# A change to a kernel

A Trainium2 kernel in raw Bass. Each change is traced through the code before it is run; then its result is given, and at the end why.

## The inputs

From the reference program:

~~~python
D_MODEL = 1024
BATCH = 1
SEQ = 256
DEPTH = 2
HEAD_DIM = 64
GROUP_W = D_MODEL // 4
MIX_W = 4 * GROUP_W
DIFF_HEADS = GROUP_W // HEAD_DIM
DIFF_QK_DIM = HEAD_DIM // 2
CONV_W = GROUP_W
CONV_KERNEL = 31
GMLP_HEADS = GROUP_W // HEAD_DIM
GMLP_W = GROUP_W
CHUNK = 128
FOX_HEADS = GROUP_W // HEAD_DIM
FOX_W = GROUP_W
D_FF = ((8 * D_MODEL // 3 + 127) // 128) * 128
Q_BLOCK = 128
N_MOD = 9
EPS = 1e-6
NEG_INF = -1e30
DIFF_Q0 = 0
DIFF_K0 = DIFF_Q0 + DIFF_HEADS * 2 * DIFF_QK_DIM
DIFF_V0 = DIFF_K0 + DIFF_HEADS * 2 * DIFF_QK_DIM
CONV0 = DIFF_V0 + DIFF_HEADS * HEAD_DIM
GMLP0 = CONV0 + 2 * CONV_W
FOX_Q0 = GMLP0 + 2 * GMLP_W
FOX_K0 = FOX_Q0 + FOX_W
FOX_V0 = FOX_K0 + FOX_W
FOX_F0 = FOX_V0 + FOX_W
IN_COLS = FOX_F0 + FOX_HEADS
DIL_GROUPS = ((128, 1), (512, 4), (2048, 16))
HEADS_PER_DIL_GROUP = 4
N_HEADS_A = HEADS_PER_DIL_GROUP * len(DIL_GROUPS)
N_HEADS_B = 6
N_HEADS_C = 6
N_HEADS = N_HEADS_A + N_HEADS_B + N_HEADS_C
MIX_WIDTH = N_HEADS * HEAD_DIM
def setup_inputs(seed=0):
    out = dict(first_inputs(seed))
    for name, value in second_inputs(seed + 1).items():
        if name != "x":
            out[name + "_2"] = value
    return out
def setup_inputs(seed=0):
    import zlib
    import numpy as np
    out = dict(_drawn_inputs(seed))
    spreads = {}
    factors = {'diff_qk_g': 7.763,
     'diff_out_g': 5.028,
     'conv_b': 7.022,
     'conv_norm_g': 5.49,
     'conv_norm_b': 8.0,
     'gmlp_norm_g': 8.0,
     'gmlp_norm_b': 8.0,
     'gmlp_bs': 3.074,
     'fox_qk_g': 8.0}
    for name, (base, spread) in spreads.items():
        noise = np.random.default_rng([zlib.crc32(name.encode()), seed]).standard_normal(out[name].shape)
        drawn = base * np.exp(spread * noise) if base else spread * noise
        out[name] = jnp.asarray(drawn.astype(out[name].dtype))
    for name, factor in factors.items():
        out[name] = (out[name] * factor).astype(out[name].dtype)
    return out
~~~

## The kernel

This version passes the check below. Parts that the changes do not touch are left out, as marked.

~~~python
from contextlib import ExitStack
import math
import numpy as np
import concourse.bass as bass
from concourse import mybir
F32 = mybir.dt.float32
F32R = mybir.dt.float32r
ALU = mybir.AluOpType
ACT = mybir.ActivationFunctionType
AX = mybir.AxisListType
P = 128
D = 1024
S = 256
L = 2
KT = D // P
D_FF = ((8 * D // 3 + 127) // 128) * 128
FT = D_FF // P
PAIRS = D_FF // 256
EPS = 1e-6
NEG = -1e30
MOD_TILES = 9 * KT
ADA_COLS = 512
ADA_CHUNKS = 9 * D // ADA_COLS
ADA_FIRST = 2 * D // ADA_COLS
RING = 4
SCW = 384
CONV_K = 31
MIXW2 = 24 * 64
R_ADA_B, R_NORM_G, R_CONV_B, R_CONV_G, R_CONV_NB = 0, 72, 96, 98, 100
R_DQ, R_DK, R_FQ, R_FK, R_DO = 102, 103, 104, 105, 106
N_ROWS = 107
O_CW = 128
O_WST = O_CW + 64
O_BS = O_WST + 512
O_GG = O_BS + 256
O_LAM = O_GG + 512
O_WF = O_LAM + 128
O_FB = O_WF + 32
N_PAR = O_FB + 4
def constant_tables():
    at, parts = {}, []
    def put(name, a):
        at[name] = sum(p.shape[1] for p in parts)
        parts.append(np.asarray(a, np.float32).reshape(P, -1))
# ... lines 45 to 57 left out
        for half in (0, 8):
# ... lines 59 to 62 left out
    def by_query(seen):
        m = seen(np.arange(S)[:, None] - np.arange(S)[None, :])
        m = np.where(m, 0.0, NEG)
        return np.concatenate([m[:P, :P], m[P:, :]], axis=1)
# ... lines 67 to 71 left out
    before = (k < q).astype(np.float32)
    before = np.concatenate([before[:P, :], before[P:, P:]], axis=1)
# ... lines 74 to 81 left out
    put("lam_init", np.tile([[x, 1 - x] for x in init], (P, 1, 1)).reshape(P, 2 * L))
# ... lines 83 to 85 left out
    def __init__(self):
        self.totals, self.marks = {}, {}
ROTARY_LANES = [i + 8 if i < 8 else i - 8 if i < 16 else i for i in range(32)]
MIX_EARLY = (4, 5, 2, 3)
PARTS = ("pre", *(f"{block}{layer}" for block in ("one", "two") for layer in range(2)), "post")
class Engine:
    def __init__(self, e, own, plan, old):
        self.e, self.own, self.plan, self.old = e, own, plan, old
        self.part, self.layer, self.count = "pre", None, {}
    def layers(self, block):
        for layer in range(L):
            self._begin(f"{block}{layer}")
            self.layer = layer
            yield layer
        self.layer = None
        self._begin(PARTS[PARTS.index(self.part) + 1])
    def _begin(self, part):
        self._close()
        self.part, self.count = part, {}
    def _close(self):
        for k, v in self.count.items():
            self.plan.totals[k, self.part] = v
    def step(self, mark=None, sem=None, by=1):
        s = sem or self.own
        self.count[s.name] = self.count.get(s.name, 0) + by
        if mark:
            self.plan.marks[self.part, mark] = (s.name, self.part, self.count[s.name])
        return by
    def alias(self, mark, part, other):
        self.plan.marks[self.part, mark] = self.plan.marks[part, other]
    def _value(self, name, part, n):
        if not self.old.totals:
            return 1
        return sum(self.old.totals.get((name, q), 0) for q in PARTS[:PARTS.index(part)]) + n
    def at(self, mark=None):
        if mark is None:
            return self._value(self.own.name, self.part, self.count.get(self.own.name, 0))
        if not self.old.marks:
            return 1
        for part in PARTS[PARTS.index(self.part)::-1]:
            if (part, mark) in self.old.marks:
                return self._value(*self.old.marks[part, mark])
        raise KeyError(mark)
    def _chunks(self, phase, n, one, two):
        layer = self.layer or 0
        return n + (layer * one if phase in ONE else L * one + layer * two)
    def split_chunk(self, phase, i):
        return self._chunks(phase, SPLIT_START[phase] + i, SPLIT_CHUNKS["one"], SPLIT_CHUNKS["two"])
    def freed(self, phase, i, before=False):
        return self._chunks(phase, (START[phase] + i) // RING + (1 if before else 2),
                            CHUNKS["one"] // RING, CHUNKS["two"] // RING)
    def arrived(self, phase, i):
        n = START[phase] + i
        y = 2 if phase in TWO else 0
        loads = n // RING + 1 + (y if phase in TWO and n >= START["y"] else 0)
        return 16 * self._chunks(phase, loads, CHUNKS["one"] // RING, CHUNKS["two"] // RING + y)
ONE = {"f1in": 2 * PAIRS, "f1out": 16, "z": 12, "o": 4, "f2in": 2 * PAIRS, "f2out": 16}
TWO = {"z2": 32, "y": 4, "wo": 4, "up": 16, "dn": 16}
CHUNKS = {"one": sum(ONE.values()), "two": sum(TWO.values())}
assert CHUNKS["one"] % RING == 0 and CHUNKS["two"] % RING == 0
START = {}
# ... lines 147 to 151 left out
FF_PARTS = ((0, 6), (6, 6), (12, 5), (17, 5))
DN_PARTS = ((0, 8), (8, 8), (16, 8), (24, 8))
assert sum(n for _, n in FF_PARTS) == FT
SPLIT_START, SPLIT_CHUNKS = {}, {}
# ... lines 156 to 162 left out
ADA_AT = {("f1in", p): 3 + p for p in range(1, 9)}
ADA_AT.update({("f1out", g): 12 + g for g in range(4)})
ADA_AT.update({("f2in", p): 15 + p for p in range(1, 7)})
def ada_chunk(phase, step, layer):
    c = ADA_AT.get((phase, step))
    if c is None or c >= ADA_CHUNKS and layer + 1 == L:
        return None
    return (layer, c) if c < ADA_CHUNKS else (layer + 1, c - ADA_CHUNKS)
ADA_BATCHES = ((4, 8), (12, 4), (16, 6))
def ada_place(c):
    return (c + ADA_CHUNKS if c < ADA_FIRST else c) - ADA_FIRST
def ada_column(c):
    return 4 * c if c >= ADA_FIRST else MOD_TILES + 4 * c
def ada_sums(layer, c):
    return {0: 0, 2: 1}[c] if layer == 0 and c < ADA_FIRST else ADA_CHUNKS * layer + c - 2
Z_UNITS = (("ca", (0, 1), 768, False), ("cg", (2, 3), 1024, False), ("dq", (4,), 0, False), ("dk", (5,), 256, False),
# ... lines 179 to 182 left out
ROTARY = Z2_ORDER[:10]
BEFORE_HEADS = 13
Z2_UNITS = tuple((i, (2 * p, 2 * p + 1) if p < 2 else (p + 2,), 256 * i, 12 <= i < 18) for p, i in enumerate(Z2_ORDER))
def between_heads():
    halves_ = iter([(p, half) for p in range(BEFORE_HEADS, 30) for half in range(2)])
    return [tuple(next(halves_) for _ in range(n)) for n in (3,) * 4 + (2,) * 7 + (1,) * 8]
Z2_BETWEEN = between_heads()
AFTER_F2, AFTER_DN = ("f1", "z2 0"), ("z2 1", "final")
def slot_of(phase, i):
    return (START[phase] + i) % RING
def split_slot(phase, i):
    return (SPLIT_START[phase] + i) % 2
def k_tiles(phase, i):
    if phase in ("f1out", "f2out"):
        return FF_PARTS[i % 4]
    if phase == "dn":
        return DN_PARTS[i % 4]
    if phase[0] == "z" and i < 4:
        return 4 * (i % 2), 4
    return 0, 8
def halves(phase, i):
    n = k_tiles(phase, i)[1]
    return (0, (n + 1) // 2), ((n + 1) // 2, n // 2)
def out_bank(g, c):
    return 2 - 2 * (g % 2) + c
class Head:
    def __init__(self, name, kind, maps, out_tile, half):
        self.name, self.kind, self.maps, self.out_tile, self.half = name, kind, maps, out_tile, half
HEADS_ONE = [Head(f"d{h}", "diff", [(4 * (h // 2) + 2 * (h % 2) + c, h // 2, h // 2, "causal") for c in range(2)],
                  h // 2, h % 2) for h in range(4)]
HEADS_ONE += [Head(f"x{h}", "fox", [(h, h // 2, h // 2, "causal")], h // 2, h % 2) for h in range(4)]
HEADS_TWO = [Head(f"a{j}", "soft", [(4 * g + j, (4 * g + j) // 2, (4 * g + j) // 2, f"window{g}") for g in range(3)],
# ... lines 215 to 219 left out
ARENA = 20480 + 2 * 6 * SCW
def lag(heads, j):
    return 1 if len(heads[j].maps) == 3 else 2
STEPS_AFTER = 3
SLOTS = 6
def place_heads(heads):
    n = {"two banks": 0, "four banks": 0, "stick banks": 0, "tp": 0, "pb": 0, "ps": 0}
    banks = {"two banks": (2, 3), "four banks": (2, 3, 0, 1), "stick banks": (2, 3, 4, 5), "pb": (4, 5)}
    last = {}
    def take(kind, size, frees):
        i = n[kind] % size
        n[kind] += 1
        if kind in banks:
            kind, i = "bank", banks[kind][i]
        before = last.get((kind, i))
        last[kind, i] = frees
        return i, before
# ... lines 237 to 252 left out
IN_NAMES = ["x", "c", "ada_w", "ada_b", "norm_g", "ffn1_w_in", "ffn1_w_out", "ffn2_w_in", "ffn2_w_out", "w_in",
# ... lines 254 to 256 left out
def build(nc, dram, out, at, old):
    plan = Plan()
    with ExitStack() as ctx:
        def sb(name, *shape, dtype=F32):
            return ctx.enter_context(nc.sbuf_tensor(name, [P, *shape], dtype))
        def sem(name):
            return ctx.enter_context(nc.semaphore(name))
        bank = ctx.enter_context(nc.psum_tensor("bank", [P, 8, 512], F32))
        ring = sb("ring", RING, 8, 256)
        w_hi, w_lo = sb("w_hi", 2, 8, 256, dtype=F32R), sb("w_lo", 2, 8, 256, dtype=F32R)
# ... lines 267 to 283 left out
        def rounded(name, start, *dims):
            assert start + int(np.prod(dims)) <= ARENA
            return nc.alloc_sbuf_tensor_at(name, [P, *dims], dtype=F32R, offset=arena_at + 4 * start)
        def view(start, *dims):
            n = int(np.prod(dims))
            assert start + n <= ARENA
            v = arena[:, start:start + n]
            names = " ".join(f"d{i}" for i in range(len(dims)))
            if len(dims) == 1:
                return v
            return v.rearrange(f"p ({names}) -> p {names}", **{f"d{i}": d for i, d in enumerate(dims[1:], 1)})
# ... lines 295 to 336 left out
        def tab(name, n=P, off=0):
            return const[:, at[name] + off:at[name] + off + n]
# ... lines 339 to 343 left out
        vector_done, pool_done = sem("vector_done"), sem("pool_done")
# ... lines 345 to 356 left out
        def done_by(mark):
            return {"turned": tensor_done, "arg": tensor_done, "out": tensor_done, "copied": scalar_done,
                    "max": vector_done, "sp": vector_done, "neg": vector_done}[mark.split()[0]]
# ... lines 360 to 367 left out
        def _(sp):
            eng = Engine(sp, weights_used, plan, old)
            sp.dma_start(x_rows,
                         dram["x"][0].rearrange("(t p) d -> p t d", p=P)).then_inc(x_in, 16)
            def ada_source(layer, c, k0=0, nk=KT):
                return dram["ada_w"][layer, k0 * P:(k0 + nk) * P, c * ADA_COLS:(c + 1) * ADA_COLS] \
                    .rearrange("(k p) n -> p k n", p=P)
            def ada_fill(layer, c):
                n = ada_sums(layer, c)
                if (layer, c) == (0, ADA_FIRST + 1):
                    sp.wait_ge(tensor_done, eng.at("first ada 1"))
                else:
                    sp.wait_ge(ada_summed, n - 1)
                sp.sem_inc(passed[2], 1)
                sp.dma_start(ada[:, c % 2], ada_source(layer, c)).then_inc(ada_in[c % 2], 16)
            def load(dst, src):
                sp.dma_start(dst, src).then_inc(rows_in, 16)
                n_rows[0] += 1
# ... lines 386 to 405 left out
            def fill(phase, i, nk, *sources):
                s = slot_of(phase, i)
                sp.wait_ge(weights_free[s], eng.freed(phase, i, before=True))
                sp.sem_inc(passed[2], 1)
                k = 0
                for src in sources:
                    n = src.shape[1]
                    assert k + n <= nk
                    sp.dma_start(ring[:, s, k:k + n, :], src).then_inc(weights_in[s], 16)
                    k += n
            def chunk(w, layer, k0, nk, col):
                return w[layer, k0 * P:(k0 + nk) * P, col:col + 256].rearrange("(k p) n -> p k n", p=P)
            def param_loads():
                def load(dst, src):
                    sp.dma_start(dst, src).then_inc(params_in, 16)
                    n_params[0] += 1
# ... lines 422 to 446 left out
            def ffn(s, w_in, w_out, layer):
# ... lines 448 to 458 left out
                    if of:
                        ada_fill(*of)
                for i in range(16):
                    of = ada_chunk(s + "out", i // 4, layer) if i % 4 == 0 else None
                    if of:
                        ada_fill(*of)
                    k0, nk = FF_PARTS[i % 4]
                    fill(s + "out", i, nk, chunk(w_out, layer, k0, nk, 256 * (i // 4)))
            for layer in eng.layers("one"):
                ffn("f1", dram["ffn1_w_in"], dram["ffn1_w_out"], layer)
                for _, chunks, col, _ in Z_UNITS:
                    for j, i in enumerate(chunks):
                        nk = 8 // len(chunks)
                        fill("z", i, nk, chunk(dram["w_in"], layer, nk * j, nk, col))
                for i in range(4):
                    fill("o", i, 8, chunk(dram["w_out"], layer, 0, 8, 256 * i))
                ffn("f2", dram["ffn2_w_in"], dram["ffn2_w_out"], layer)
            for layer in eng.layers("two"):
                for _, chunks, col, _ in Z2_UNITS:
                    for j, i in enumerate(chunks):
                        nk = 8 // len(chunks)
                        fill("z2", i, nk, chunk(dram["w_in_2"], layer, nk * j, nk, col))
                for i in range(4):
                    fill("y", i, 8, chunk(dram["w_out_a_2"], layer, 0, 2, 256 * i),
                         chunk(dram["w_out_b_2"], layer, 0, 3, 256 * i), chunk(dram["w_out_c_2"], layer, 0, 3, 256 * i))
                for i in range(4):
                    fill("wo", i, 8, chunk(dram["w_o_2"], layer, 0, 8, 256 * i))
                for i in range(16):
                    fill("up", i, 8, chunk(dram["w_up_2"], layer, 0, 8, 256 * i))
                for i in range(16):
                    k0, nk = DN_PARTS[i % 4]
                    fill("dn", i, nk, chunk(dram["w_down_2"], layer, k0, nk, 256 * (i // 4)))
            for t in range(2):
                for j in range(2):
                    sp.wait_ge(scalar_done, eng.at(f"result {t} {j}"))
                    sp.dma_start(out[0, t * P:(t + 1) * P, 512 * j:512 * (j + 1)],
                                 result_rows[:, t, 512 * j:512 * (j + 1)]).then_inc(stored, 16)
            sp.wait_ge(stored, 64)
        @block.gpsimd
        def _(pool):
            eng = Engine(pool, pool_done, plan, old)
            def split(phase, i):
                r, q = slot_of(phase, i), split_slot(phase, i)
                for half, done in enumerate((weights_split, weights_free[r])):
                    k0, n = halves(phase, i)[half]
                    ks = slice(half * 4, half * 4 + n)
                    pool.wait_ge(weights_rounded, eng.split_chunk(phase, i) * 2 + half + 1)
                    pool.tensor_tensor(w_lo[:, q, ks], ring[:, r, k0:k0 + n], w_hi[:, q, ks], ALU.subtract) \
                        .then_inc(done, 1)
            for layer in eng.layers("one"):
                for phase in ("f1in", "f1out", "z", "o", "f2in", "f2out"):
                    for i in range(ONE[phase]):
                        split(phase, i)
            for layer in eng.layers("two"):
                for phase in ("z2", "wo", "up", "dn"):
                    for i in range(TWO[phase]):
                        split(phase, i)
            eng._close()
        @block.tensor
        def _(pe):
            eng = Engine(pe, tensor_done, plan, old)
            mm = pe.matmul
            for slot in weights_free:
                pe.sem_inc(slot, 1)
            pe.sem_inc(weights_used, eng.step(None, weights_used, 4))
            def turn(dst, src, mark=None):
                n = src.shape[0]
                i = pe.transpose(dst, src, ident[0:n, 0:n])
                if mark:
                    i.then_inc(tensor_done, eng.step(mark))
            def terms(out, w, w_lo, x, x_lo, token_major, start, stop):
                for i, (a, b) in enumerate(((w, x), (w, x_lo), (w_lo, x))):
                    if token_major:
                        a, b = b, a
                    last = mm(out, a, b, start=start and i == 0, stop=stop and i == 2)
                return last
            def half_ready(phase, i, half):
                if half == 0:
                    pe.wait_ge(weights_split, eng.split_chunk(phase, i) + 1)
                else:
                    pe.wait_ge(weights_free[slot_of(phase, i)], eng.freed(phase, i))
            def product(phase, chunks, outs, token_major=False, free=(), first=None, part=(0, 1)):
                for by, mark in free:
                    pe.wait_ge(by, eng.at(mark))
                def cols(c):
                    return (slice(0, 256), slice(c * P, (c + 1) * P)) if token_major \
                        else (slice(c * P, (c + 1) * P), slice(0, S))
                for i in chunks:
                    q = split_slot(phase, i)
                    for half, (k0, n) in enumerate(halves(phase, i)):
                        if half not in part:
                            continue
                        half_ready(phase, i, half)
                        for k in range(n if first else 0):
                            kx, kw = k_tiles(phase, i)[0] + k0 + k, half * 4 + k
                            pe.wait_ge(scalar_done, eng.at(f"hi {first} {kx}"))
                            for c in range(2):
                                ws = cols(c)[0]
                                mm(outs[c], w_hi[:, q, kw, ws], hn[:, kx], start=kx == 0 and c == 0, stop=False)
                                mm(outs[c], w_lo[:, q, kw, ws], hn[:, kx], start=False, stop=False)
                            pe.wait_ge(vector_done, eng.at(f"split {first} {kx}"))
                            for c in range(2):
                                last = mm(outs[c], w_hi[:, q, kw, cols(c)[0]], hn_lo[:, kx],
                                          start=False, stop=kx == KT - 1 and c == 1)
                        for c, k in [] if first else [(c, k) for c in range(2) for k in range(n)]:
# ... lines 564 to 567 left out
                        last.then_inc(weights_used, eng.step(f"used {phase} {i}" if half else
                                                             f"half used {phase} {i}", weights_used))
            def out_product(phase, chunks, x, outs, done, free, last_x):
                total = sum(k_tiles(phase, i)[1] for i in chunks)
                for i in chunks:
# ... lines 573 to 575 left out
                    for half, (k0, n) in enumerate(halves(phase, i)):
                        half_ready(phase, i, half)
                        for c in range(2):
# ... lines 579 to 589 left out
                            elif half and i == chunks[-1]:
                                last.then_inc(tensor_done, eng.step(done))
            def mixed_product(i, ks=(), ready={}):
                q, outs = split_slot("o", i), [bank[:, 2 * (i % 2) + c, 0:S] for c in range(2)]
                ends = (1, 7) if i == 0 else (3, 7)
# ... lines 595 to 619 left out
            def merged_product(i):
                q, outs = split_slot("wo", i), [bank[:, 2 * (i % 2) + c, 0:S] for c in range(2)]
                for half in range(2):
                    half_ready("wo", i, half)
                    for ks in ((0, 1), (2, 3)) if i == 0 else ((0, 1, 2, 3),):
                        if i == 0:
                            pe.wait_ge(vector_done, eng.at("merged parts 3" if half and ks[0] else "merged parts 2"))
                        for c in range(2):
                            if i >= 2 and half == 0:
# ... lines 629 to 636 left out
            def norm_sum(n):
                pe.wait_ge(vector_done, eng.at(f"added {n} 5"))
                mm(norm_total, ones, square_sum[:], start=True, stop=False)
                for k in (6, 7):
                    pe.wait_ge(scalar_done, eng.at(f"square {n} {k}"))
                    last = mm(norm_total, ones, square[:, k % 2], start=False, stop=(k == 7))
                last.then_inc(tensor_done, eng.step(f"sum {n}"))
            def ada_reduce(layer, c):
                n, col = ada_sums(layer, c), ada_column(c)
                pe.wait_ge(ada_summed, n + 1)
                for j in range(4):
                    js = slice(j * P, (j + 1) * P)
                    last = mm(bank[:, 7, col + j:col + j + 1], ada_acc[:, n % 2, js], ones[:, 0:1], start=True, stop=True)
                last.then_inc(ada_reduced, 1)
# ... lines 651 to 661 left out
            def ada_product(c, parts):
                k = 0
                for i, nk in parts:
                    pe.wait_ge(first_ada_in[i], 16)
                    for j in range(nk):
                        last = mm(bank[0:1, 1, :], cond[:, k:k + 1], first_ada[i][:, j], start=(k == 0), stop=(k == KT - 1))
                        k += 1
                last.then_inc(tensor_done, eng.step(f"first ada row {c}"))
            def ada_turn(c):
                pe.wait_ge(scalar_done, eng.at(f"ada row {c}"))
                col = ada_column(c)
                for j in range(4):
                    last = mm(bank[:, 7, col + j:col + j + 1], ada_row[:, c // 2, j * P:(j + 1) * P], ones[0:1, 0:1],
                              start=True, stop=True)
                last.then_inc(tensor_done, eng.step(f"first ada {c}"))
# ... lines 677 to 703 left out
            def stick_scores(b, q, k):
                mm(b[:, 0:256], k[:, 0:P], q, start=True, stop=False, skip_group_check=True)
                mm(b[:, 256:384], k[:, P:S], q[:, P:S], start=False, stop=False, skip_group_check=True)
                for c0 in (0, 256):
                    last = mm(b[:, c0:c0 + P], ident_r[:], unseen[:], start=False, stop=c0 > 0, skip_group_check=True)
                return last
            def scores(hd, q, k, maps=(0, 1)):
                for m, (qi, ki, _, _) in enumerate(hd.maps):
# ... lines 712 to 726 left out
                    last.then_inc(tensor_done, eng.step(f"scores {hd.name} {m}"))
            def turned(hd, q, k, tile):
                if hd.kind == "stick":
                    b, sp_ = bank[:, hd.sb[0][0]], tile[:, hd.tp[1][0], :]
# ... lines 731 to 735 left out
                    return
                pe.wait_ge(vector_done, eng.at(f"scaled {hd.name}"))
                for m in range(len(hd.pb)):
                    pb, free = hd.pb[m]
# ... lines 740 to 744 left out
            def outputs(heads, i, v, tt):
# ... lines 746 to 761 left out
                eng.alias(f"out {pair[0].name}", eng.part, f"out {pair[1].name}")
            def attention(heads, q_of, tile, tt, filler):
                for i in range(len(heads) + STEPS_AFTER):
                    if i < len(heads):
# ... lines 766 to 780 left out
            for layer in eng.layers("one"):
# ... lines 782 to 791 left out
                def z_unit(i):
                    name, chunks, _, tm = Z_UNITS[i]
                    b = bank[:, i % 4].rearrange("p (c s) -> p c s", c=2)
                    product("z", chunks, (b[:, 0], b[:, 1]), token_major=tm,
                            first="z" if i == 0 else None,
                            free=(z_free[name],) if name in z_free else ())
                def group_sum(name, group, b):
                    pe.wait_ge(scalar_done, eng.at(f"{name} squares"))
                    mm(bank[:, b], tab(group), qs[:, 0 if name in ("dq", "fq", "od") else 1, :],
                       start=True, stop=True).then_inc(tensor_done, eng.step(f"{name} sum"))
# ... lines 802 to 829 left out
                pe.wait_ge(vector_done, eng.at("forget rows"))
                pe.wait_ge(vector_done, eng.at("fk scaled"))
                def between(i, rest):
                    if rest:
# ... lines 834 to 859 left out
            for layer in eng.layers("two"):
                norm_sum(f"z2 {layer}")
                def freed_by(p):
                    i = Z2_UNITS[p][0]
                    return (vector_done, f"by cos {i}") if i in ROTARY else (scalar_done, f"z2 out {i}")
                def z2_unit(p, part=(0, 1)):
                    _, chunks, _, tm = Z2_UNITS[p]
                    b = (bank[:, p % 4] if p < BEFORE_HEADS else bank[:, p % 2]).rearrange("p (c s) -> p c s", c=2)
                    before = p - (4 if p <= BEFORE_HEADS else 2)
                    product("z2", chunks, (b[:, 0], b[:, 1]), token_major=tm, part=part,
                            free=(freed_by(before),) if before >= 0 and 0 in part else (),
                            first=f"z2 {layer}" if p == 0 else None)
                for p in range(BEFORE_HEADS):
                    z2_unit(p)
                pe.wait_ge(vector_done, eng.at(f"rotated {ROTARY[-1]}"))
                pe.wait_ge(scalar_done, eng.at("z2 out 14"))
                pe.wait_ge(vector_done, eng.at("unseen in parts"))
                def filler(i, rest):
                    for p, half in Z2_BETWEEN[i][1:] if rest else Z2_BETWEEN[i][:1]:
                        z2_unit(p, (half,))
                    if not rest:
                        return
                    for unit, step in ((15, 5), (16, 9), (5, 11), (11, 11), (17, 13)):
                        if step == i:
                            pe.wait_ge(scalar_done, eng.at(f"z2 out {unit}"))
                attention(HEADS_TWO, lambda hd: (q2, k2, v2), tile2, turned2, filler)
                y_parts = (("a", 0, 2), ("b", 2, 3), ("c", 5, 3))
                for i in range(4):
                    s = slot_of("y", i)
                    pe.wait_ge(weights_in[s], eng.arrived("y", i))
                    if i == 0:
                        pe.wait_ge(scalar_done, eng.at("z2 out 29"))
                    if i >= 2:
                        pe.wait_ge(vector_done, eng.at(f"merged {i - 2}"))
# ... lines 894 to 919 left out
            def token_sum(squares, stop):
                for t in range(2):
                    last = mm(bank[:, 4, t:t + 1], squares[:, t * P:(t + 1) * P], ones[:, 0:1],
                              start=squares is first_six and t == 0, stop=stop and t == 1, skip_group_check=True)
                return last
# ... lines 925 to 942 left out
        def _(act):
            eng = Engine(act, scalar_done, plan, old)
            f = act.activation
            def load(dst, src):
                act.dma_start(dst, src).then_inc(tables_in, 16)
# ... lines 948 to 961 left out
            def round_half(phase, i, half):
                r, q = slot_of(phase, i), split_slot(phase, i)
                k0, n = halves(phase, i)[half]
                act.wait_ge(weights_used, eng.split_chunk(phase, i) * 2 + half + 1)
                f(w_hi[:, q, half * 4:half * 4 + n], ring[:, r, k0:k0 + n], ACT.Copy).then_inc(weights_rounded, 1)
            def round_chunk(phase, i):
                act.wait_ge(weights_in[slot_of(phase, i)], eng.arrived(phase, i))
                for half in range(2):
                    round_half(phase, i, half)
            def round_to(phase, n):
                for i in range(ahead[0], n + 1):
                    round_chunk(phase, i)
                ahead[0] = max(ahead[0], n + 1)
            def functions(name):
                act.preload_act_table_set(name)
            ln_exp = "natural_log_exp_and_others"
            def take_squares(n, ks):
                for k in ks:
                    act.wait_ge(vector_done, eng.at(f"h {n} {k}"))
                    if k >= 3:
                        act.wait_ge(vector_done, eng.at(f"added {n} {k - 2}"))
                    f(square[:, k % 2] if k else norm_rstd, h[:, k], ACT.Square) \
                        .then_inc(scalar_done, eng.step(f"square {n} {k}"))
            def norm_root(n, dst=norm_rstd, scale=-0.5):
                act.wait_ge(tensor_done, eng.at(f"sum {n}"))
                f(rstd[:], norm_total, ACT.Ln, bias=eps, scale=1.0 / D).then_inc(scalar_done, eng.step())
                act.wait_ge(scalar_done, eng.at())
                f(dst, rstd[:], ACT.Exp, scale=scale).then_inc(scalar_done, eng.step(f"rstd {n}"))
            def weigh_up(ks, gain_at):
                for k in ks:
                    act.wait_ge(vector_done, eng.at(f"h up {k}"))
                    if k >= 2:
                        act.wait_ge(vector_done, eng.at(f"split up {k - 2}"))
                    gain = norm2[:, gain_at + k:gain_at + k + 1]
                    f(normed[:, k % 2], h[:, k], ACT.Identity, scale=gain).then_inc(scalar_done, eng.step())
                    f(hn[:, k, :], h[:, k], ACT.Identity, scale=gain).then_inc(scalar_done, eng.step(f"hi up {k}"))
# ... lines 998 to 1012 left out
            def squares_and_norm(n, phase, shift=None):
                round_chunk(phase, 0)
                act.wait_ge(weights_in[slot_of(phase, 1)], eng.arrived(phase, 1))
                round_half(phase, 1, 0)
                take_squares(n, (6, 7))
                if phase[0] == "z":
                    round_half(phase, 1, 1)
                    norm(n, phase, shift)
                else:
                    norm(n, phase, shift, late=((4, 1),))
# ... lines 1023 to 1043 left out
            def squares(name, b, j, i):
                round_to("z", i + 1)
                act.wait_ge(weights_used, eng.at(f"used z {i}"))
                f(qs[:, j], bank[:, b], ACT.Square).then_inc(scalar_done, eng.step(f"{name} squares"))
            def group_rstd(name, b, j, width, after=None):
                act.wait_ge(tensor_done, eng.at(f"{name} sum"))
                if after:
                    act.wait_ge(vector_done, eng.at(after))
                f(rr[:, j], bank[:, b], ACT.Ln, bias=eps, scale=1.0 / width).then_inc(scalar_done, eng.step())
                act.wait_ge(scalar_done, eng.at())
                f(rr[:, j], rr[:, j], ACT.Exp, scale=-0.5).then_inc(scalar_done, eng.step(f"{name} rstd"))
            def exps(hd, tile):
                st = stat[:, hd.u % 4]
                if hd.kind == "stick":
                    t = tile[:, hd.tp[0][0]]
                    act.wait_ge(tensor_done, eng.at(f"scores {hd.name} 0"))
                    if hd.tp[0][1]:
                        act.wait_ge(done_by(hd.tp[0][1]), eng.at(hd.tp[0][1]))
                    f(t, bank[:, hd.sb[0][0], 0:SCW], ACT.Abs).then_inc(scalar_done, eng.step())
                    act.wait_ge(scalar_done, eng.at())
                    f(t, t, ACT.Exp, scale=-1.0).then_inc(scalar_done, eng.step())
# ... lines 1065 to 1070 left out
                for m in range(n):
                    b = 6 + (2 * m if hd.kind == "diff" else 0)
                    for j, (c0, c1) in enumerate(((0, P), (P, SCW))):
                        t = tile[:, hd.tp[m][0], c0:c1]
                        f(t, t, ACT.Exp, bias=st[:, b + j:b + j + 1], scale=scale,
                          accum_out=st[:, 10 + 2 * m + j:11 + 2 * m + j]) \
                            .then_inc(scalar_done, eng.step(f"exp {hd.name}" if m == n - 1 and j else None))
            def copies(hd, tile, tt):
                if hd.kind == "stick":
                    act.wait_ge(tensor_done, eng.at(f"arg {hd.name}"))
# ... lines 1081 to 1085 left out
                for m in range(len(hd.pb)):
# ... lines 1087 to 1089 left out
                    f(tt[:, hd.ps[m][0]], bank[:, hd.pb[m][0], 0:SCW], ACT.Copy) \
                        .then_inc(scalar_done, eng.step(f"copied {hd.name} {m}"))
            def attention(heads, tile, tt, between, after):
                for i in range(len(heads) + STEPS_AFTER):
                    if i < len(heads):
                        exps(heads[i], tile)
                    between(i)
                    for j, hd in enumerate(heads):
                        if j + lag(heads, j) == i:
                            copies(hd, tile, tt)
                    after(i)
            def copy_row(c):
                act.wait_ge(tensor_done, eng.at(f"first ada row {c}"))
                f(ada_row[:, c // 2], bank[0:1, 1, :], ACT.Copy).then_inc(scalar_done, eng.step(f"ada row {c}"))
# ... lines 1104 to 1108 left out
            for layer in eng.layers("one"):
# ... lines 1110 to 1165 left out
                def mix_high(k):
                    f(mix_hi[:, k:k + 2], mix[:, k:k + 2], ACT.Copy).then_inc(scalar_done, eng.step(f"mix hi {k}"))
                def between(i):
# ... lines 1169 to 1185 left out
                    if i == 8:
# ... lines 1187 to 1189 left out
                        for j in range(2):
                            f(mix[:, 2 + j, :], cd[:, j, :], ACT.Silu,
                              bias=par[:, R_CONV_NB + j:R_CONV_NB + j + 1],
                              scale=par[:, R_CONV_G + j:R_CONV_G + j + 1]) \
                                .then_inc(scalar_done, eng.step("conv done" if j else None))
                        act.wait_ge(scalar_done, eng.at("conv done"))
                        mix_high(2)
                    if i == 9:
# ... lines 1198 to 1212 left out
            for layer in eng.layers("two"):
                squares_and_norm(f"z2 {layer}", "z2")
                ahead[0] = 2
                def copy_out(p):
                    i, chunks, _, _ = Z2_UNITS[p]
                    act.wait_ge(weights_used, eng.at(f"used z2 {chunks[-1]}"))
                    b = bank[:, p % 4] if p < BEFORE_HEADS else bank[:, p % 2]
                    b = b.rearrange("p (t s) -> p t s", t=2)
                    if i == 5:
                        for a in range(2):
                            f(q2[:, 4 * i:4 * i + 4, :].rearrange("p (t a) s -> p t a s", a=2)[:, :, a], b, ACT.Identity,
                              scale=tab("in64_eighth", 1, a)).then_inc(scalar_done, eng.step(f"z2 out {i}" if a else None))
                        return
                    if i == 11:
# ... lines 1227 to 1229 left out
                    else:
                        dst = gates[:, 2 * (i - 18):2 * (i - 17), :]
                    f(dst, b, ACT.Copy).then_inc(scalar_done, eng.step(f"z2 out {i}"))
                for p in range(BEFORE_HEADS):
                    round_to("z2", Z2_UNITS[p][1][-1] + 1)
# ... lines 1235 to 1237 left out
                def between(i):
                    for p, half in Z2_BETWEEN[i + 1] if i + 1 < len(Z2_BETWEEN) else ():
                        if half == 0:
                            round_to("z2", p + 2)
                def after(i):
                    for p, half in Z2_BETWEEN[i]:
                        if half == 1:
                            copy_out(p)
                attention(HEADS_TWO, tile2, turned2, between, after)
                def merged_hi(i):
                    act.wait_ge(vector_done, eng.at(f"merged {i}"))
                    f(merged_parts[:, 0, 2 * i:2 * i + 2], merged[:, 2 * i:2 * i + 2], ACT.Copy) \
                        .then_inc(scalar_done, eng.step(f"merged hi {i}"))
                functions("sigmoid_and_others")
                for i in range(4):
                    if i == 2:
                        act.wait_ge(scalar_done, eng.at("z2 out 29"))
                    for br in range(3):
                        g = gates[:, 8 * br + 2 * i:8 * br + 2 * i + 2, :]
# ... lines 1257 to 1309 left out
        def _(dve):
            eng = Engine(dve, vector_done, plan, old)
            tt, ts, stt = dve.tensor_tensor, dve.tensor_scalar, dve.scalar_tensor_tensor
            def col(t, i):
                return t[:, i:i + 1]
            def partial_sum(n, src, part, dst):
                nk = KT
                ts(part, src[:, 0], col(cond, 0), None, ALU.mult).then_inc(vector_done, eng.step())
                for k in range(1, nk - 1):
                    dve.wait_ge(vector_done, eng.at())
                    stt(part, src[:, k], col(cond, k), part, ALU.mult, ALU.add).then_inc(vector_done, eng.step())
                dve.wait_ge(vector_done, eng.at())
                stt(dst, src[:, nk - 1], col(cond, nk - 1), part, ALU.mult, ALU.add).then_inc(ada_summed, 1)
# ... lines 1323 to 1351 left out
            def modulation(layer, first, last):
                if layer == first == 0:
                    dve.wait_ge(ada_reduced, 2)
                    dve.wait_ge(tensor_done, eng.at("first ada 3"))
                    sums = bank[:, 7, MOD_TILES:MOD_TILES + last]
                else:
                    place = 4 * ada_place(first // 4)
                    sums = ada_folded[:, place:place + last - first]
                tt(mod[:, first:last], sums, par_all[:, layer, first:last], ALU.add) \
                    .then_inc(vector_done, eng.step())
                dve.wait_ge(vector_done, eng.at())
            def add_squares(n, g):
                for k in (2 * g, 2 * g + 1):
                    dve.wait_ge(vector_done, eng.at())
                    dve.wait_ge(scalar_done, eng.at(f"square {n} {k}"))
                    if k:
                        tt(norm_rstd if k < 5 else square_sum[:], square[:, k % 2], norm_rstd, ALU.add) \
                            .then_inc(vector_done, eng.step(f"added {n} {k}"))
# ... lines 1370 to 1406 left out
            def gated_scale(dst, scale_at, gain_at):
                return stt(der[:, dst:dst + 8], mod[:, scale_at:scale_at + 8], 1.0,
                           par[:, gain_at:gain_at + 8], ALU.add, ALU.mult)
            def ffn(s, gate_at, layer, following):
                for p in range(PAIRS):
# ... lines 1412 to 1423 left out
                    tt(gated[:, 2 * p:2 * p + 2, 1, :], bank[:, 2 * j].rearrange("p (c s) -> p c s", c=2),
                       gated[:, 2 * p:2 * p + 2, 0, :], ALU.subtract).then_inc(parts_done, eng.step(f"{s} gated {p}", parts_done))
                if s == "f1":
                    ada_fold(layer, 0)
# ... lines 1428 to 1431 left out
                for g in range(4):
# ... lines 1433 to 1437 left out
                    for c in range(2):
# ... lines 1439 to 1443 left out
                        stt(h[:, k], bank[:, out_bank(g, c), 0:S], col(der, 24 + k), h[:, k], ALU.mult, ALU.add) \
                            .then_inc(vector_done, eng.step(f"h {following} {k}"))
            def maxima(hd, tile, maps=(0, 1, 2)):
                st = stat[:, hd.u % 4]
                if hd.kind == "stick":
                    t, sp_ = tile[:, hd.tp[0][0]], tile[:, hd.tp[1][0]]
                    if hd.tp[1][1]:
                        dve.wait_ge(tensor_done, eng.at(hd.tp[1][1]))
                    dve.wait_ge(scalar_done, eng.at(f"ln {hd.name}"))
                    stt(sp_, bank[:, hd.sb[0][0], 0:SCW], 0.0, t, ALU.max, ALU.add) \
                        .then_inc(vector_done, eng.step(f"sp {hd.name}"))
                    return
                for m, (_, _, _, mask) in enumerate(hd.maps):
                    if m not in maps:
                        continue
                    dve.wait_ge(tensor_done, eng.at(f"scores {hd.name} {m}"))
                    dve.sem_inc(passed[1], 1)
                    for j, (c0, c1) in enumerate(((0, P), (P, SCW))):
                        dve.tensor_tensor_reduce(
                            out=tile[:, hd.tp[m][0], c0:c1], in0=bank[:, hd.sb[m][0], c0:c1],
                            in1=tab(mask, c1 - c0, c0), scale=1.0, scalar=-3e38, op0=ALU.add, op1=ALU.max,
                            accum_out=st[:, 2 * m + j:2 * m + j + 1]) \
                            .then_inc(vector_done, eng.step(f"max {hd.name} {m}" if j else None))
                if len(hd.maps) - 1 not in maps:
                    return
                dve.wait_ge(vector_done, eng.at())
                if hd.kind == "diff":
                    i = ts(st[:, 6:10], st[:, 0:4], -(32 ** -0.5), None, ALU.mult)
                elif len(hd.maps) == 1:
                    i = ts(st[:, 6:8], st[:, 0:2], -1.0, None, ALU.mult)
                else:
                    i = dve.tensor_reduce(st[:, 6:8], st[:, 0:6].rearrange("p (m j) -> p j m", j=2), AX.X, ALU.max,
                                          negate=True)
                i.then_inc(vector_done, eng.step(f"neg {hd.name}"))
            def scaling(hd, tile):
                if hd.kind == "stick":
                    return
                st = stat[:, hd.u % 4]
                dve.wait_ge(scalar_done, eng.at(f"exp {hd.name}"))
                n = len(hd.maps)
                if n == 3:
                    dve.tensor_reduce(st[:, 8:10], st[:, 10:16].rearrange("p (m j) -> p j m", j=2),
                                      AX.X, ALU.add).then_inc(vector_done, eng.step())
                    dve.wait_ge(vector_done, eng.at())
                r0, r1 = (8, 10) if n == 3 else (10, 14) if n == 2 else (10, 12)
                dve.reciprocal(st[:, r0:r1], st[:, r0:r1]).then_inc(vector_done, eng.step())
                dve.wait_ge(vector_done, eng.at())
                if hd.kind == "diff":
                    ts(st[:, 12:14], st[:, 12:14], small[:, 4:5], None, ALU.mult).then_inc(vector_done, eng.step())
                    dve.wait_ge(vector_done, eng.at())
                    for j, (c0, c1) in enumerate(((0, P), (P, SCW))):
                        a, b = (tile[:, hd.tp[m][0], c0:c1] for m in range(2))
                        ts(a, a, st[:, 10 + j:11 + j], None, ALU.mult).then_inc(vector_done, eng.step())
                        dve.wait_ge(vector_done, eng.at())
                        stt(a, b, st[:, 12 + j:13 + j], a, ALU.mult, ALU.add) \
                            .then_inc(vector_done, eng.step(f"scaled {hd.name}" if j else None))
                    return
                for m in range(n):
                    for j, (c0, c1) in enumerate(((0, P), (P, SCW))):
                        a = tile[:, hd.tp[m][0], c0:c1]
                        ts(a, a, st[:, r0 + j:r0 + j + 1], None, ALU.mult) \
                            .then_inc(vector_done, eng.step(f"scaled {hd.name}" if m == n - 1 and j else None))
            def pair_out(heads, i, dst):
                hd = heads[i]
                if hd.half == 0:
                    return
                dve.wait_ge(tensor_done, eng.at(f"out {hd.name}"))
                b, mark = bank[:, 6 + hd.pair % 2, 0:S], f"heads {heads[0].name} {hd.pair}"
                hi, *lo = dst(hd)
                dve.tensor_copy(hi, b).then_inc(vector_done, eng.step(None if lo else mark))
                for part in lo:
                    dve.wait_ge(vector_done, eng.at())
                    tt(part, b, hi, ALU.subtract).then_inc(vector_done, eng.step(mark))
            tap = [0]
            def conv_taps(n):
                for j in range(tap[0], min(tap[0] + n, CONV_K)):
                    if j:
                        dve.wait_ge(vector_done, eng.at())
                    for i in range(2):
                        w = col(par, O_CW + 2 * j + i)
                        src = yp[:, i, j:j + S]
                        part = bank[:, 7, i * S:(i + 1) * S]
                        if j == 0:
                            ins = ts(part, src, w, col(par, R_CONV_B + i), ALU.mult, ALU.add)
                        else:
                            ins = stt(cv[:, i, :] if j == CONV_K - 1 else part, src, w, part, ALU.mult, ALU.add)
                        ins.then_inc(vector_done, eng.step("conv out" if j == CONV_K - 1 and i else None))
                tap[0] += n
            def attention(heads, tile, dst, filler):
                for i in range(len(heads) + STEPS_AFTER):
                    three = i < len(heads) and len(heads[i].maps) == 3
                    if i < len(heads):
                        maxima(heads[i], tile, (0, 1) if three else (0, 1, 2))
                    for j, hd in enumerate(heads):
                        if j + 1 == i:
                            scaling(hd, tile)
                    if three:
                        maxima(heads[i], tile, (2,))
                    for j in range(len(heads)):
                        if j + lag(heads, j) + 1 == i:
                            pair_out(heads, j, dst)
                    filler(i)
            for layer in eng.layers("one"):
# ... lines 1547 to 1578 left out
                dve.wait_ge(vector_done, eng.at())
                tt(wf_parts[:, 1], forget, wf_parts[:, 0], ALU.subtract).then_inc(vector_done, eng.step())
                dve.wait_ge(vector_done, eng.at())
                for i, whole in enumerate((wf_hi, wf_lo)):
# ... lines 1583 to 1587 left out
                def scale_q(name, b, j, dst, gain, maps):
                    dve.wait_ge(scalar_done, eng.at(f"{name} rstd"))
                    for i in range(2):
                        for m in range(maps):
                            stt(dst[:, maps * i + m, :], bank[:, b, i * S:(i + 1) * S], gain(m),
                                rr[:, j, i * S:(i + 1) * S], ALU.mult, ALU.mult) \
                                .then_inc(vector_done, eng.step(f"{name} scaled" if i and m == maps - 1 else None))
                dve.wait_ge(scalar_done, eng.at("conv gate"))
                dve.wait_ge(weights_used, eng.at("used z 1"))
# ... lines 1597 to 1609 left out
                dve.wait_ge(scalar_done, eng.at("lambda exp"))
                tt(small[:, 4:5], small[:, 3:4], small[:, 2:3], ALU.subtract).then_inc(vector_done, eng.step())
                dve.wait_ge(vector_done, eng.at())
                tt(small[:, 4:5], small[:, 4:5], lam_init[:, 0:1], ALU.subtract).then_inc(vector_done, eng.step())
                dve.wait_ge(vector_done, eng.at())
                dve.wait_ge(scalar_done, eng.at("forget ln"))
                ts(ft[:, 1, :], bank[:, 4, 0:S], col(small, 8), 0.0, ALU.add, ALU.min) \
                    .then_inc(vector_done, eng.step())
                dve.wait_ge(vector_done, eng.at())
                tt(ft[:, 1, :], ft[:, 1, :], ft[:, 0, :], ALU.subtract).then_inc(vector_done, eng.step())
                dve.wait_ge(vector_done, eng.at())
                dve.tensor_tensor_scan(ft[:, 2, :], ones[:, 0:1].to_broadcast([P, S]), ft[:, 1, :], 0.0,
# ... lines 1622 to 1637 left out
                for c in range(2):
                    ts(vg[:, c, :], vg[:, c, :], small[:, 16 + 2 * c:17 + 2 * c], small[:, 20 + c:21 + c],
                       ALU.subtract, ALU.mult).then_inc(vector_done, eng.step())
                dve.wait_ge(vector_done, eng.at())
                gain = par[:, O_GG:O_GG + 512].rearrange("p (k s) -> p k s", k=2)
# ... lines 1643 to 1647 left out
                for j in range(4):
# ... lines 1649 to 1652 left out
                    bias = par[r, O_BS + (j // 2) * P:O_BS + (j // 2 + 1) * P].rearrange("p (o t) -> p o t", o=1)
                    tt(dst, b, bias.to_broadcast([64, 2, P]), ALU.add).then_inc(vector_done, eng.step())
                    dve.wait_ge(vector_done, eng.at())
                    tt(dst, dst, u_[r, j // 2, :].rearrange("p (c t) -> p c t", c=2), ALU.mult) \
                        .then_inc(vector_done, eng.step("mixed out" if j == 3 else None))
                def mix_low(k):
                    dve.wait_ge(scalar_done, eng.at(f"mix hi {k}"))
                    tt(mix_lo[:, k:k + 2], mix[:, k:k + 2], mix_hi[:, k:k + 2], ALU.subtract) \
                        .then_inc(vector_done, eng.step(f"mix parts {k}"))
# ... lines 1662 to 1701 left out
            for layer in eng.layers("two"):
# ... lines 1703 to 1709 left out
                for n, i in enumerate(ROTARY):
                    dve.wait_ge(weights_used, eng.at(f"used z2 {Z2_UNITS[n][1][-1]}"))
                    src = bank[:, n % 4].rearrange("p (c s) -> p c s", c=2)
                    rot = bank[:, 5 + n % 2].rearrange("p (c s) -> p c s", c=2)
# ... lines 1714 to 1732 left out
                    else:
                        k0 = 2 * (i - 6)
                        if half:
                            dve.tensor_copy(k2[:, k0 + 1, :], src[:, 1]).then_inc(vector_done, eng.step(f"by cos {i}"))
                        tt(k2[:, k0:k0 + t, :], rot[:, 0:t], by_cos[:, 0:t], ALU.add) \
                            .then_inc(vector_done, eng.step(f"rotated {i}"))
# ... lines 1739 to 1775 left out
                for i in range(16):
# ... lines 1777 to 1786 left out
                    tt(up2[:, two, 1, :], bank[:, i % 4].rearrange("p (c s) -> p c s", c=2), up2[:, two, 0, :],
                       ALU.subtract).then_inc(parts_done, eng.step(f"up split {i}", parts_done))
                for g in range(4):
                    if g:
# ... lines 1791 to 1805 left out
def kernel(**inputs):
    import concourse.bacc as bacc
    from concourse.bass_utils import run_bass_kernel_spmd
    table, at = constant_tables()
    arrays = {name: np.ascontiguousarray(inputs[name]) for name in IN_NAMES}
    arrays["constants"] = table
    def program(old):
        nc = bacc.Bacc("TRN2", target_bir_lowering=False, num_devices=1)
        dram = {n: nc.dram_tensor(f"in_{n}", a.shape, mybir.dt.from_np(a.dtype), kind="ExternalInput").ap()
                for n, a in arrays.items()}
        out = nc.dram_tensor("out_0", (1, S, D), F32, kind="ExternalOutput").ap()
        return nc, build(nc, dram, out, at, old)
# ... lines 1818 to 1822 left out
~~~

## The check

Each version is built for the chip and then run in the instruction-level simulator with its race detector on. The run must end, and the outputs must be finite and agree with the reference within bounds. A version can fail by a data race, a semaphore race, a deadlock, NaN or inf, wrong values, a read of memory that it has not written, or a refusal by the build. The simulator fills memory that was never written with NaN and refuses most reads of bytes that still belong to an earlier tile.

## Change 1, to the kernel above

~~~diff
--- before.py
+++ after.py
@@ -1486,6 +1486,16 @@
                                       AX.X, ALU.add).then_inc(vector_done, eng.step())
                     dve.wait_ge(vector_done, eng.at())
                 r0, r1 = (8, 10) if n == 3 else (10, 14) if n == 2 else (10, 12)
+                if hd.kind == "soft":
+                    weight = bank[:, 7, S + 2 * (hd.u % 4):S + 2 * (hd.u % 4) + 2]
+                    dve.reciprocal(weight, st[:, r0:r1]).then_inc(vector_done, eng.step())
+                    dve.wait_ge(vector_done, eng.at())
+                    for m in range(n):
+                        for j, (c0, c1) in enumerate(((0, P), (P, SCW))):
+                            a = tile[:, hd.tp[m][0], c0:c1]
+                            tt(a, a, weight[:, j:j + 1].to_broadcast([P, c1 - c0]), ALU.mult) \
+                                .then_inc(vector_done, eng.step(f"scaled {hd.name}" if m == n - 1 and j else None))
+                    return
                 dve.reciprocal(st[:, r0:r1], st[:, r0:r1]).then_inc(vector_done, eng.step())
                 dve.wait_ge(vector_done, eng.at())
                 if hd.kind == "diff":
~~~

### Trace

1. The diff has one hunk, in `scaling` on the vector engine. For `hd.kind == "soft"` the reciprocal no longer overwrites `st[:, r0:r1]`; it goes to `weight = bank[:, 7, S + 2*(hd.u % 4) : +2]`, which is PSUM bank 7, fp32 columns 256 to 263. The scale becomes `tensor_tensor` with a broadcast `[P,1]` operand from PSUM, in place of `tensor_scalar` with a pointer scalar. Marks `scaled ...` keep their names. Semaphore touched: `vector_done`.

2. Which heads take the branch? `HEADS_TWO` begins with `Head(f"a{j}", "soft", [... for g in range(3)]`, so n == 3 and r0, r1 = 8, 10. Lines 215 to 219 are left out; other soft heads with one map may exist, giving (10, 12). Both widths are two columns, so `weight` has shape [P, 2] and the source has shape [P, 2]. Fox and diff keep the old path.

3. Operand legality. The reciprocal reads SBUF `st` and writes fp32 PSUM; the Trainium skill's PSUM page allows VectorE writes of 4-byte dtypes. The `tt` has `a` in SBUF and `weight` in PSUM: one PSUM tensor input, within the limit of one. `weight[:, j:j+1].to_broadcast([P, c1-c0])` has widths 128 and 256; the passing code uses the same method on `ones[:, 0:1]`. Partition starts are all 0, so no quadrant differs. These operands are admissible.

4. Same-engine order. The reciprocal increments `vector_done` with `eng.step()`, then `dve.wait_ge(vector_done, eng.at())` covers it before the first `tt`. For n == 3 the `tensor_reduce` into `st[:, 8:10]` is waited as before. The six `tt` write disjoint tile ranges; the last of them carries the mark, as before. Step counts are recomputed through `plan`/`old`, since `eng.step` feeds the totals. Order within the engine closes.

5. Does anyone else use bank 7 in block two while heads run? `pair_out` reads `b = bank[:, 6 + hd.pair % 2, 0:S]`, so bank 7 columns 0 to 255 hold the output of odd pairs. Columns 256 to 263 are disjoint in bytes, yet bank and quadrants are the same. The tensor engine writes those outputs in `outputs`, whose body is left out, but the bank is fixed by `pair_out`'s read.

6. Is a PE write into bank 7 ordered against the new DVE accesses? Run the schedule. At step i, DVE does `maxima(heads[i])`, `scaling(heads[i-1])`, then `pair_out` for j with j + lag + 1 == i. With lag 1 (three maps), the outputs of a half-1 head j are read at step j + 2; with lag 2, at j + 3. So the `outputs` matmuls of a half-1 head j run between the copies of head j (step j + lag) and `pair_out` in DVE's step j + lag + 1.

7. Concretely, suppose pair 1 is a2, a3 with half 1 at a3 (three-map heads, lag 1). The matmuls into bank 7 need the ScalarE copies of a3, which come after `scaled a3`, in DVE step 4. DVE then goes on to step 5: `maxima(heads[5])`, `scaling(heads[4])`, and only then `pair_out(a3)` with its `wait_ge(tensor_done, eng.at("out a3"))`. So `scaling(heads[4])` precedes the wait.

8. Does something in `scaling(heads[4])` order it behind the PE write? Its waits are `wait_ge(scalar_done, "exp ...")` and own-engine waits; `maxima(heads[5])` waits on `scores ...`. The scores of head 5 could be queued on the PE before the outputs of head 3; the PE `attention` body is left out, but its loop starts with `if i < len(heads)`, the place for scores. `exp` of head 4 comes in ScalarE's step 4, before the copies of step 4. Nothing printed after the copies stands before this scaling.

9. Would a soft head fall on that place? Soft heads a0 to a3 have scalings in steps 1 to 4. If pairs number 0 and 1 for them, bank 7 is first written for pair 1 from about step 4 on, once a2 and a3 are turned and copied; a3's own scaling precedes its copies. If `outputs` writes the pair at its second half only, which the alias `out pair[0]` to `out pair[1]` suggests, the a heads alone may escape. The remaining heads (B and C, six each) are omitted; some are "stick", which `scaling` skips, and the others would be single-map soft heads, since only four kinds of code are visible: diff, soft, stick, fox. Six soft single-map heads following or interleaved would meet odd pairs.

10. Other bank 7 users in block two: `rot` uses banks 5 and 6; `z2_unit` banks 0 to 3; `token_sum` bank 4. Ada columns and `conv_taps` use bank 7 in block one, earlier on these engines. In `conv_taps`, `part` spans columns 0 to 511, but in layers one only. These close.

11. Forecast: the values are right and the operands legal, but the `weight` accesses share bank 7's quadrants with PE output matmuls of odd pairs, and the only printed wait between them, `out {hd.name}` in `pair_out`, comes after scaling. The PSUM page makes different addresses in one bank and quadrant a collision. The most likely failure is a bank conflict, reported as a data race; the omitted head list leaves a margin.

Verdict before the run: it fails with a data race (chance of passing: 24 in 100).

### Result

The version failed with a data race.

~~~text
PsumBankConflict: PSUM bank conflict (core 0): PE WRITE(bank) and the earlier DVE READ(bank) both use PSUM bank 7, partitions 0-31, and nothing orders them: the earlier instruction is DVE instruction #1292 and engine PE is only synchronized with DVE instructions through #1284.
Prior Instruction I-24246 : DVE TensorTensor out=[dt.float32@arena_set+20608:[[25088, 128], [1, 256]]] in=[dt.float32@arena_set+20608:[[25088, 128], [1, 256]], dt.float32@bank_set+3841:[[4096, 128], [0, 256]]] op=AluOpType.mult  update:S[vector_done]++1
Current Instruction I-12425 :  PE Matmult wait:S[scalar_done]>=307 out=[dt.float32@bank_set+3584:[[4096, 64], [1, 256]]] in=[dt.float32@arena_set+22784:[[25088, 128], [1, 256]], dt.float32@arena_set+9344:[[25088, 128], [1, 64]]] start_tensor_calc=True stop_tensor_calc=False tile_size=(128, 64) tile_position=(0, 0) 
~~~

## Trying a fix

Steps 5 to 8 found it: `weight` set DVE #1292's read at bank+3841, bank 7 column 257, against the PE write at bank+3584; PE is synchronized only through #1284. The repair takes storage outside PSUM; `st[:, 0:2]` is spent once `neg` and `exp` finish.

~~~diff
--- before.py
+++ after.py
@@ -1488,5 +1488,5 @@
                 r0, r1 = (8, 10) if n == 3 else (10, 14) if n == 2 else (10, 12)
                 if hd.kind == "soft":
-                    weight = bank[:, 7, S + 2 * (hd.u % 4):S + 2 * (hd.u % 4) + 2]
+                    weight = st[:, 0:2]
                     dve.reciprocal(weight, st[:, r0:r1]).then_inc(vector_done, eng.step())
                     dve.wait_ge(vector_done, eng.at())
~~~

The weights leave PSUM, so bank 7 again sees only the output matmuls and `pair_out`. The reciprocal still avoids its source columns, and the broadcast multiply stays. New risk: columns 0 and 1 of `st` held the maxima, but `neg` has consumed them, likely before the awaited `exp`, and the next head with that `hd.u % 4` rewrites them on the same engine. Instruction counts are unchanged; a hidden second fault is the remaining doubt. Chance of passing: 92 in 100.

The patched version passed the check.

The pass confirms that `scaling` no longer meets PE in bank 7; the patched version was not run on a chip. The patch cures the fault by moving the weights to SBUF and adds no wait. It gives up the PSUM placement, while the separate `weight` and the broadcast multiply stay. That `exp` follows `neg` was read into left-out lines, as "likely" says. The try's "only" about bank 7 holds at most while the heads of block two run: in block one, `conv_taps` and the ada columns use that bank too.

## Why change 1 failed

The rule is on the Trainium skill's PSUM page: a TensorE write and a VectorE access to one bank and quadrant at the same time raise `PSUM_COLLISION`, whatever the addresses. Before the change, `scaling` kept its reciprocals in `st`, in SBUF, and touched no PSUM. A chip that overlapped the two would raise that error, and the read could return wrong data; that overlap was not run.

The trace in hindsight. Steps 5 to 8 decided it: same bank and quadrants, disjoint columns, and no printed wait placing `scaling` on either side of the odd pair's matmuls. Step 9 rested on the omitted head list, and step 8's place for the scores on the omitted PE `attention` body. The message settles that nothing orders an odd pair's output against a soft head's scaling in bank 7. It shows a write of 64 output partitions at tile position (0, 0), likely the half-0 side of a pair, and a column that belongs to `hd.u % 4` equal to 0; both fit the `scaling(heads[4])` of step 7 without proving it.

To carry over. When a change moves a small scratch value into unused columns of a PSUM bank, look for every other engine that uses that bank and quadrant, and for a wait ordering each of those accesses against the new ones; disjoint columns do not help.
